# A change to a kernel

A Trainium2 kernel in raw Bass. Each change is traced through the code before it is run; then its result is given, and at the end why.

## The inputs

From the reference program:

~~~python
D_MODEL = 2048
BATCH = 1
SEQ = 512
DEPTH = 2
DEC_BATCH = 8
DEC_SEQ = 4
PAST_LEN = 512
PAGE_SIZE = 128
F32 = jnp.float32
GROUP_W = D_MODEL // 4
RET_HEADS = 4
RET_DV = GROUP_W // RET_HEADS
RET_DK = RET_DV // 2
RET_CHUNK = 128
SB_HEADS = 4
SB_HD = GROUP_W // SB_HEADS
SB_BLOCK = 128
DSA_HEADS = 4
DSA_HD = GROUP_W // DSA_HEADS
IDX_HEADS = 8
IDX_HD = 64
DSA_TOPK_MAX = 256
DSA_BLOCK = 128
DSA_CACHE_W = 2 * DSA_HD + IDX_HD
RW_HD = 64
RW_HEADS = GROUP_W // RW_HD
RW_DECAY_LORA = 96
RW_A_LORA = 96
SHIFT_W = 3 * GROUP_W + RW_DECAY_LORA + RW_A_LORA
RW_LN_EPS = 64e-5
NORM_EPS = 1e-6
ROPE_BASE = 10000.0
IN_COLS = sum(n for _, n in COL_SIZES)
kernel_name = 'hybrid_ret_sb_dsa_rwkv7_step'
_drawn_inputs = setup_inputs
def setup_inputs(seed: int = 0) -> dict:
    key = jax.random.key(seed)
    ks = jax.random.split(key, 24)
    n_pages = PAST_LEN // PAGE_SIZE
    n_used = DEC_BATCH * n_pages
    n_pool = n_used + max(1, n_used // 4)
    nrm = lambda k, s, sc: sc * jax.random.normal(k, s, F32)
    x_prompt = nrm(ks[0], (BATCH, SEQ, D_MODEL), 1.0)
    x_sample = nrm(ks[1], (DEC_BATCH, DEC_SEQ, D_MODEL), 1.0)
    cache_sb_kv = nrm(ks[2], (DEPTH, n_pool, PAGE_SIZE, 2, SB_HEADS, SB_HD), 1.0)
    cache_dsa = nrm(ks[3], (DEPTH, n_pool, PAGE_SIZE, DSA_CACHE_W), 1.0)
    state_ret = nrm(ks[4], (DEPTH, DEC_BATCH, RET_HEADS, RET_DK, RET_DV), 0.5)
    state_wkv = nrm(ks[5], (DEPTH, DEC_BATCH, RW_HEADS, RW_HD, RW_HD), 0.3)
    state_shift = nrm(ks[6], (DEPTH, DEC_BATCH, SHIFT_W), 1.0)
    page_table = jax.random.permutation(ks[7], n_pool)[:n_used].reshape(DEC_BATCH, n_pages).astype(jnp.int32)
    norm_g = 1.0 + nrm(ks[8], (DEPTH, D_MODEL), 0.02)
    w_in = nrm(ks[9], (DEPTH, D_MODEL, IN_COLS), D_MODEL ** -0.5)
    shift_mu = jax.random.uniform(ks[10], (DEPTH, SHIFT_W), F32)
    rw_w0 = jax.random.uniform(ks[11], (DEPTH, GROUP_W), F32, -3.0, 0.0)
    rw_w2 = nrm(ks[12], (DEPTH, RW_DECAY_LORA, GROUP_W), 0.5 * RW_DECAY_LORA ** -0.5)
    rw_a0 = nrm(ks[13], (DEPTH, GROUP_W), 0.1)
    rw_a2 = nrm(ks[14], (DEPTH, RW_A_LORA, GROUP_W), 0.5 * RW_A_LORA ** -0.5)
    rw_kk = 0.85 + nrm(ks[15], (DEPTH, GROUP_W), 0.05)
    rw_ka = 1.0 + nrm(ks[16], (DEPTH, GROUP_W), 0.05)
    rw_rk = nrm(ks[17], (DEPTH, RW_HEADS, RW_HD), 0.1)
    rw_lnx_w = 1.0 + nrm(ks[18], (DEPTH, GROUP_W), 0.02)
    rw_lnx_b = nrm(ks[19], (DEPTH, GROUP_W), 0.01)
    w_out = nrm(ks[20], (DEPTH, D_MODEL, D_MODEL), D_MODEL ** -0.5)
    final_g = 1.0 + nrm(ks[21], (D_MODEL,), 0.02)
    return {'x_prompt': x_prompt, 'x_sample': x_sample, 'cache_sb_kv': cache_sb_kv, 'cache_dsa': cache_dsa,
            'state_ret': state_ret, 'state_wkv': state_wkv, 'state_shift': state_shift, 'page_table': page_table,
            'norm_g': norm_g, 'w_in': w_in, 'shift_mu': shift_mu, 'rw_w0': rw_w0, 'rw_w2': rw_w2,
            'rw_a0': rw_a0, 'rw_a2': rw_a2, 'rw_kk': rw_kk, 'rw_ka': rw_ka, 'rw_rk': rw_rk,
            'rw_lnx_w': rw_lnx_w, 'rw_lnx_b': rw_lnx_b, 'w_out': w_out, 'final_g': final_g}
def setup_inputs(seed=0):
    import zlib
    import numpy as np
    out = dict(_drawn_inputs(seed))
    spreads = {}
    factors = {'rw_kk': 3.144, 'rw_lnx_w': 6.727, 'rw_lnx_b': 24.228, 'final_g': 7.618}
    for name, (base, spread) in spreads.items():
        noise = np.random.default_rng([zlib.crc32(name.encode()), seed]).standard_normal(out[name].shape)
        drawn = base * np.exp(spread * noise) if base else spread * noise
        out[name] = jnp.asarray(drawn.astype(out[name].dtype))
    for name, factor in factors.items():
        out[name] = (out[name] * factor).astype(out[name].dtype)
    return out
~~~

## The kernel

This version passes the check below. Parts that the changes do not touch are left out, as marked.

~~~python
from contextlib import ExitStack, contextmanager
import numpy as np
import concourse.bass as bass
from concourse import mybir
F32 = mybir.dt.float32
F32R = mybir.dt.float32r
I32 = mybir.dt.int32
ALU = mybir.AluOpType
ACT = mybir.ActivationFunctionType
AX = mybir.AxisListType
P = 128
D = 2048
KT = D // P
DEPTH = 2
NP = 512
NB = 8
DS = 4
NS = NB * DS
NT = NP + NS
QB = NP // P
TT = QB + 1
PAST = 512
PAGES = PAST // P
POOL = 40
GW = 512
DSA_W = 320
SHIFT_W = 1728
# ... lines 28 to 30 left out
C = 64
NC = NP // C
H8 = 8
# ... lines 34 to 46 left out
PRM_ROWS = ROW_MU + 14
def constants():
    f = np.float32
    at, parts = {}, []
    def add(name, a):
        a = np.asarray(a, f).reshape(len(a), -1)
        full = np.zeros((P, a.shape[1]), f)
        full[: len(a)] = a
        at[name] = (sum(x.shape[1] for x in parts), a.shape[1])
        parts.append(full)
# ... lines 57 to 67 left out
    add("ret_mask_s", np.stack([np.where(same & (dt >= 0), np.exp(np.maximum(dt, 0) * g), 0) for g in LOG_G], 1))
    qdec = np.zeros((P, 2, 4)); kdec = np.zeros((P, 2, 4))
    qdec[:, 0] = np.exp((i[:, None] + 1) * LOG_G); kdec[:, 0] = np.exp((P - 1 - i[:, None]) * LOG_G)
    qdec[:NS, 1] = np.exp((t[:, None] % DS + 1) * LOG_G); kdec[:NS, 1] = np.exp((DS - 1 - t[:, None] % DS) * LOG_G)
    add("qdec", qdec); add("kdec", kdec)
    pos = np.zeros((P, TT), f)
    for a in range(QB):
        pos[:, a] = a * P + i
    pos[:NS, QB] = PAST + t % DS
    inv = (1.0 / (10000.0 ** (np.arange(32, dtype=f) / f(32)))).astype(f)
    ang = (pos[:, :, None] * inv).astype(f).astype(np.float64)
    add("cos", np.cos(ang)); add("sin", np.sin(ang))
    add("cosk", np.cos(ang) * 0.125); add("sink", np.sin(ang) * 0.125)
    add("seq_of", (t[:, None] // DS == np.arange(NB)[None]))
    add("before_s", same & (t[:, None] < t[None]))
    add("dsa_neg", np.where(i[None] <= i[:, None], 0, NEG))
    row = np.arange(P) % NS
# ... lines 85 to 94 stand in the diff
AT, TABLE = constants()
@contextmanager
def stage(nc, signals):
    with nc.Block() as block:
        yield block
    nc.gpsimd.sem_clear(range(signals[0].num, signals[-1].num + 1))
    nc.all_engine_barrier()
class Steps:
    def __init__(self, engine, sem):
        self.engine, self.sem, self.n = engine, sem, 0
    def __call__(self, instruction):
# ... lines 106 to 110 left out
    def then(self, instruction):
        self(instruction)
        self.wait()
class Loads:
    def __init__(self, engine, sem):
        self.engine, self.sem, self.n = engine, sem, 0
# ... lines 117 to 162 left out
def scope(nc, ctx):
    def sb(name, shape, dt=F32):
        return ctx.enter_context(nc.sbuf_tensor(name, shape, dt))
    def ps(name, shape):
        return ctx.enter_context(nc.psum_tensor(name, shape, F32))
    return sb, ps
def turn(nc, k, name, jobs):
    turned, kept_v, kept_s = k.signals[:3]
    R = 4
    with ExitStack() as ctx:
        _, ps = scope(nc, ctx)
        banks = ps(f"{name}_banks", [P, R, 512])
        with stage(nc, k.signals) as block:
            @block.tensor
            def _(pe):
                for n, (pieces, _) in enumerate(jobs):
# ... lines 179 to 182 left out
                    for piece in pieces:
                        rows, cols = piece.shape
                        last = pe.transpose(banks[0:cols, n % R, at:at + rows], piece, k.c("ident")[0:rows, 0:rows])
                        at += rows
                    last.then_inc(turned, 1)
            def copies(engine, copy, kept, odd):
                for n, (_, outs) in enumerate(jobs):
                    if n % 2 != odd:
                        continue
                    engine.wait_ge(turned, n + 1)
# ... lines 193 to 196 left out
            def _(dve):
                copies(dve, dve.tensor_copy, kept_v, 0)
            @block.scalar
            def _(act):
                copies(act, act.copy, kept_s, 1)
HALF_K = KT // 2
# ... lines 203 to 209 left out
def project(nc, k, l, name, weights, tiles, source, keep, gates=()):
# ... lines 211 to 215 left out
    with ExitStack() as ctx:
        _, ps = scope(nc, ctx)
        psum = ps(f"{name}_psum", [P, 2, 2, 512])
        with stage(nc, k.signals) as block:
            @block.sync
            def _(sp):
                for u in range(pieces):
                    col, width, twice = tiles[u // 2]
                    half = slice(HALF_K * (u % 2), HALF_K * (u % 2) + HALF_K)
                    if u >= 4:
                        sp.wait_ge(parted, u - 3)
                    dst = k.raw[:, u % 4, :, :]
                    if twice:
                        sp.dma_start(dst[:, :, 0:width], w_l[:, half, col:col + width]).then_inc(loaded[u % 4], 16)
# ... lines 230 to 314 left out
        sb, _ = scope(nc, ctx)
# ... lines 316 to 319 left out
            def _(act):
                for t in range(KT):
                    act.copy(hi[:, t, :], k.mixT[:, t, :]).then_inc(rounded, 1)
            @block.vector
            def _(dve):
                for t in range(KT):
                    dve.wait_ge(rounded, t + 1)
                    dve.tensor_tensor(lo[:, t, :], k.mixT[:, t, :], hi[:, t, :], ALU.subtract)
        weight_buffers(k, "out", sb)
        project(nc, k, l, "out", k.w_out, [(P * i, P, False) for i in range(KT)], (hi, lo), None)
def load_x(nc, k):
    with ExitStack() as ctx:
        sb, _ = scope(nc, ctx)
        rows = sb("x_rows", [P, 2, D])
        for a in range(TT):
            n = P if a < QB else NS
            arrived, = k.signals[:1]
            with stage(nc, k.signals) as block:
                @block.sync
                def _(sp):
                    src = k.x_prompt.rearrange("b t d -> (b t) d")[a * P:a * P + n] if a < QB else k.x_sample.rearrange("b t d -> (b t) d")
                    sp.dma_start(rows[0:n, a % 2, :], src).then_inc(arrived, 16)
                    sp.wait_ge(arrived, 16)
            turn(nc, k, f"xin{a}", [([rows[0:n, a % 2, P * (4 * q + i):P * (4 * q + i + 1)] for i in range(4)],
                 [(lambda b, n=n: b[:, 0:4 * n].rearrange("p (i t) -> p i t", t=n), k.xT[:, 4 * q:4 * q + 4, a * P:a * P + n])]) for q in range(4)])
def norm(nc, k, name, gains, out):
    squared, summed, scaled, powered, logged, normed, rounded, parted = k.signals[:8]
    with ExitStack() as ctx:
        sb, ps = scope(nc, ctx)
        sq = sb(f"{name}_sq", [P, 2, NT])
        rs = sb(f"{name}_rs", [P, NT])
# ... lines 351 to 365 left out
            def _(pe):
                for t in range(KT):
                    pe.wait_ge(squared, t + 1)
                    pe.matmul(sums[:, 0, :], k.c("ones"), sq[:, t % 2, 0:NP], start=(t == 0), stop=(t == KT - 1))
                    pe.matmul(sums[:, 1, 0:NS], k.c("ones"), sq[:, t % 2, NP:NT], start=(t == 0), stop=(t == KT - 1)).then_inc(summed, 1)
# ... lines 371 to 385 left out
def load_parameters(nc, k, l):
    with ExitStack() as ctx:
        sb, _ = scope(nc, ctx)
        rows = sb("prm_rows", [PRM_ROWS, P])
        loaded, cleared = k.signals[:2]
        with stage(nc, k.signals) as block:
            @block.vector
            def _(dve):
                dve.memset(rows[:, :], 0.0).then_inc(cleared, 1)
# ... lines 395 to 416 left out
        def _(sp):
            a, b = k.x_spill.rearrange("p (k t) -> p k t", t=NT), k.xT[:, :, :]
            (sp.dma_start(b, a) if back else sp.dma_start(a, b)).then_inc(moved, 16)
            sp.wait_ge(moved, 16)
def store_y(nc, k):
    with ExitStack() as ctx:
        sb, _ = scope(nc, ctx)
        rows = sb("fg_rows", [KT, P])
# ... lines 425 to 430 left out
            def _(sp):
                sp.dma_start(rows[:, :], k.final_g.rearrange("(n p) -> n p", p=P)).then_inc(moved, 16)
                sp.wait_ge(moved, 16)
        turn(nc, k, "fgt", [([rows[:, :]], [(lambda b: b[:, 0:KT], fg[:, :])])])
        norm(nc, k, "final", fg, yT)
        for a in range(TT):
# ... lines 437 to 439 left out
            with stage(nc, k.signals) as block:
                @block.sync
                def _(sp):
                    dst = k.y_prompt.rearrange("b t d -> (b t) d")[a * P:a * P + n] if a < QB else k.y_sample.rearrange("b t d -> (b t) d")
                    sp.dma_start(dst, y[0:n, :]).then_inc(moved, 16)
                    sp.wait_ge(moved, 16)
# ... lines 446 to 448 left out
        def _(dve):
            for i in range(3):
                dve.tensor_tensor(k.mixT[:, first + i, :], k.mixT[:, first + i, :], k.ft[:, g + i, :], ALU.mult)
        @block.gpsimd
        def _(pool):
            pool.tensor_tensor(k.mixT[:, first + 3, :], k.mixT[:, first + 3, :], k.ft[:, g + 3, :], ALU.mult)
# ... lines 455 to 459 left out
    ft = k.ft
    with ExitStack() as ctx:
        sb, ps = scope(nc, ctx)
# ... lines 463 to 466 left out
        state = sb("ret_state", [P, 2, 2 * P])
# ... lines 468 to 476 left out
        turned, loaded = k.signals[:2]
# ... lines 478 to 529 left out
        scored, masked, made, kept, grown, carried, stored = k.signals[:7]
# ... lines 531 to 561 left out
                def _(act):
                    for c in range(QB):
                        act.wait_ge(made, c + 1)
                        act.copy(k.mixT[:, 0:4, c * P:c * P + P], p_out[:, c % 2, :].rearrange("p (h t) -> p h t", h=4)).then_inc(kept, 1)
# ... lines 566 to 588 left out
        scored, masked, made, grown, spread, advanced, copied, stored = k.signals[:8]
# ... lines 590 to 618 left out
                def _(act):
                    act.wait_ge(made, 1)
                    act.copy(k.mixT[:, 0:4, NP:NT], p_out[:, 0:4 * NS].rearrange("p (h t) -> p h t", h=4)).then_inc(copied, 1)
# ... lines 622 to 653 left out
    squared, summed, scaled, powered, normed, logged = k.signals[:6]
    with ExitStack() as ctx:
        _, ps = scope(nc, ctx)
# ... lines 657 to 669 left out
            def _(pe):
                for i in range(4):
                    pe.wait_ge(squared, i + 1)
                    pe.matmul(sums[:, i % 2, 0, :], k.c("ones"), k.scratch[:, i % 2, 0:NP], start=True, stop=True)
                    pe.matmul(sums[:, i % 2, 1, 0:NS], k.c("ones"), k.scratch[:, i % 2, NP:NT], start=True, stop=True).then_inc(summed, 1)
# ... lines 675 to 684 left out
    ft = k.ft
    with ExitStack() as ctx:
        sb, ps = scope(nc, ctx)
# ... lines 688 to 694 left out
        scored, split, shrunk, logged, summed_up, weighted, exped, applied, kept, stored, own, stepped = k.signals[:12]
        units = [(h, b) for h in range(4) for b in range(QB)]
        starts = [sum(NP - P * c for c in range(b)) for b in range(QB + 1)]
        AREA = starts[QB]
        def blk(t, h, b, lo=0, hi=None):
# ... lines 700 to 781 left out
                            last = pool.tensor_tensor(w, w, k.c("before"), ALU.mult)
# ... lines 783 to 802 left out
                                dve.tensor_tensor(g[:, 0:P], g[:, 0:P], k.c("before"), ALU.mult).then_inc(logged, 1)
# ... lines 804 to 811 left out
    ft = k.ft
# ... lines 813 to 815 left out
        sb, ps = scope(nc, ctx)
# ... lines 817 to 826 left out
        loaded, turned, copied_s, copied_v, scored = k.signals[0:2], *k.signals[2:6]
# ... lines 828 to 837 left out
            def _(sp):
                load_pages(sp, 0, turned, PAGES)
# ... lines 840 to 870 left out
            def _(dve):
                copies(dve, dve.tensor_copy, copied_v, 0)
            @block.scalar
            def _(act):
                copies(act, act.copy, copied_s, 1)
        scaled, shrunk, missed, summed, weighted, done = k.signals[:6]
        paged = lambda t: t[:, 0:4, :]
        new = lambda t: t[0:NS, 4, :]
        z = (p_z[:, 0, :].rearrange("p (g c) -> p g c", g=4), p_z[0:NS, 1, 0:COLS])
        both = (paged, new)
# ... lines 881 to 927 left out
            def _(sp):
                load_pages(sp, 1, applied, 1)
# ... lines 930 to 942 left out
            def _(act):
                act.wait_ge(applied, NB)
                act.copy(k.mixT[:, 4:8, NP:NT], p_out[:, 0:COLS].rearrange("p (h t) -> p h t", h=4))
def take_top(dve, step, rounds, top, score, work):
    for r in range(rounds):
        src = score if r == 0 else work
# ... lines 949 to 951 left out
    ft = k.ft
    with ExitStack() as ctx:
        sb, ps = scope(nc, ctx)
# ... lines 955 to 962 left out
        stored, cleared, weighed = k.signals[:3]
        with stage(nc, k.signals) as block:
            @block.sync
            def _(sp):
                store = Loads(sp, stored)
                store(k.p_dsa[bass.ds(l, 1), 0].rearrange("a (n p) w -> p (a n) w", p=P), tm[:, 0:QB, 0:DSA_W])
                store(k.s_dsa[bass.ds(l, 1)].rearrange("a n t w -> (a n t) w"), tm[0:NS, QB, 0:DSA_W])
                store.wait()
            @block.gpsimd
            def _(pool):
                pool.memset(ikz[64:128, 0, :], 0.0)
                pool.memset(ikz[0:64, 1, :], 0.0)
            @block.vector
            def _(dve):
                for r in range(2):
                    dve.tensor_copy(ikz[64 * r:64 * r + 64, r, :], ft[64 * r:64 * r + 64, 6, 0:NP])
                dve.tensor_scalar(tm[:, 0:QB, 320:328], tm[:, 0:QB, 320:328], 8 ** -0.5, None, ALU.mult)
                dve.tensor_scalar(tm[0:NS, QB, 320:328], tm[0:NS, QB, 320:328], 8 ** -0.5, None, ALU.mult)
# ... lines 981 to 984 left out
    ft = k.ft
    with ExitStack() as ctx:
        sb, ps = scope(nc, ctx)
# ... lines 988 to 990 left out
        top = sb("dsa_top", [P, 8])
# ... lines 992 to 999 left out
        multiplied, rectified, added, looked, biased, exped, normed, turned, copied, applied, kept, own = k.signals[:12]
# ... lines 1001 to 1098 left out
def sparse_samples(nc, k, l, tm):
    ft = k.ft
    WIDE = PAST + NS
    cache = k.cache_dsa.rearrange("l n t w -> (l n) t w")
    with ExitStack() as ctx:
        sb, ps = scope(nc, ctx)
# ... lines 1105 to 1119 left out
            def _(pool):
                pool.memset(iq[:, :, :, :, :], 0.0)
                pool.memset(qs[:, :, :, :], 0.0).then_inc(zeroed, 1)
# ... lines 1123 to 1131 left out
                dve.tensor_tensor(wx[:, :, :], k.c("spread")[0:NS].rearrange("p (s c) -> p s c", s=NB),
                                  wv[:, :].unsqueeze(2).to_broadcast([NS, NB, P]), ALU.mult)
        with ExitStack() as inner:
# ... lines 1135 to 1209 left out
            top = sb2("dss_top", [P, 2, 8])
# ... lines 1211 to 1216 left out
            own, biased, exped, normed, turned, copied, loaded0, loaded1, applied = k.signals[:9]
# ... lines 1218 to 1246 left out
                def _(act):
                    act.wait_ge(biased, 1)
                    act.activation(logit[:, :], logit[:, :], ACT.Exp, bias=small[:, 0:1], accum_out=small[:, 1:2]).then_inc(exped, 1)
                    act.wait_ge(applied, NB)
                    act.copy(k.mixT[:, 8:12, NP:NT], p_out[:, 0:P].rearrange("p (h t) -> p h t", h=4))
# ... lines 1252 to 1266 left out
R_SLOT, WL_SLOT, K_SLOT, V_SLOT, AL_SLOT, RG_SLOT = 0, 4, 5, 9, 13, 14
# ... lines 1268 to 1271 left out
        sb, _ = scope(nc, ctx)
        k.bonus = sb("rw_bonus", [P, 4, NT])
        k.kr = sb("rw_kr", [P, 4, NC, 2, C])
        k.bk = sb("rw_bk", [P, 4, NC, 2, C])
        k.ends = sb("rw_ends", [P, 4, NC])
# ... lines 1277 to 1284 left out
def token_shift(nc, k, l):
    ft = k.ft
    with ExitStack() as ctx:
        sb, _ = scope(nc, ctx)
        rows = sb("ts_rows", [NB, SHIFT_W])
# ... lines 1290 to 1296 left out
            def _(sp):
                sp.dma_start(rows[:, :], k.state_shift[bass.ds(l, 1)].rearrange("a n w -> (a n) w")).then_inc(loaded, 16)
                sp.wait_ge(loaded, 16)
# ... lines 1300 to 1313 left out
            def _(sp):
                store = Loads(sp, loaded)
                store(k.p_shift[bass.ds(l, 1)].rearrange("a n w -> (a n) w"), last_p[:, :])
                store(k.s_shift[bass.ds(l, 1)].rearrange("a n w -> (a n) w"), last_s[:, :])
                store.wait()
# ... lines 1319 to 1333 left out
def rwkv_vectors(nc, k, l, outer):
    ft = k.ft
    sb, _ = scope(nc, outer)
    logw = sb("rv_logw", [P, 4, NT])
    beta = sb("rv_beta", [P, 4, NT])
# ... lines 1339 to 1341 left out
    with ExitStack() as ctx:
        sb2, ps = scope(nc, ctx)
# ... lines 1344 to 1349 left out
            def _(sp):
                load = Loads(sp, loaded)
                load(lora[:, 0, :], k.rw_w2[bass.ds(l, 1)].rearrange("a r c -> (a r) c"))
                load(lora[:, 1, :], k.rw_a2[bass.ds(l, 1)].rearrange("a r c -> (a r) c"))
# ... lines 1354 to 1392 left out
        squared, summed, bounded, inverted, stepped, logged = k.signals[:6]
        with stage(nc, k.signals) as block:
            @block.vector
            def _(dve):
                step = Steps(dve, stepped)
                for i in range(4):
# ... lines 1399 to 1404 left out
                    dve.wait_ge(summed, 2 * i + 1)
# ... lines 1406 to 1410 left out
                    dve.wait_ge(summed, 2 * i + 2)
# ... lines 1412 to 1415 left out
            def _(pe):
                for i in range(4):
                    for u in range(2):
# ... lines 1419 to 1423 left out
                        pe.matmul(prod[:, u, 1, 0:NS], k.c("head_ones"), tmp[:, u, NP:NT], start=True, stop=True).then_inc(summed, 1)
            @block.scalar
            def _(act):
                for i in range(4):
                    act.wait_ge(bounded, 2 * i + 2)
                    inverse_root(act, logged, tmp[:, 0, :], scale=KK_SCALE, at=i).then_inc(inverted, 1)
        lam = sb2("rv_lam", [P, 2, NP])
        exps = sb2("rv_exps", [P, 2, 3, NP])
        summed, shifted, exped, used, ended = k.signals[:5]
        with stage(nc, k.signals) as block:
            @block.vector
            def _(dve):
                for i in range(5):
                    if i < 4:
# ... lines 1438 to 1440 left out
                        dve.tensor_tensor_scan(lam[:, i % 2, :], k.c("chunk_in"), w, 0.0, ALU.mult, ALU.add).then_inc(summed, 1)
                        dve.wait_ge(summed, i + 1)
                        dve.tensor_tensor(tmp[:, i % 2, 0:NP], lam[:, i % 2, :], w, ALU.subtract).then_inc(shifted, 1)
                    if i >= 1:
# ... lines 1445 to 1452 left out
                        dve.tensor_copy(k.ends[:, j, :], up[:, :, C - 1]).then_inc(used, 1)
            @block.scalar
            def _(act):
                for i in range(4):
                    if i >= 2:
                        act.wait_ge(used, i - 1)
                    act.wait_ge(summed, i + 1)
# ... lines 1460 to 1465 left out
def rwkv_samples(nc, k, l):
    HALF = 32
    with ExitStack() as ctx:
        sb, _ = scope(nc, ctx)
        rows = sb("rs_rows", [NS, 6, GW])
# ... lines 1471 to 1473 left out
        state = sb("rs_state", [P, HALF, C])
# ... lines 1475 to 1477 left out
        other = sb("rs_other", [P, DS, HALF])
# ... lines 1479 to 1482 left out
        with stage(nc, k.signals) as block:
            @block.sync
            def _(sp):
                sp.dma_start(k.sample_rows, rows[:, :, :].rearrange("p v c -> p (v c)")).then_inc(stored, 16)
# ... lines 1487 to 1501 left out
            def _(dve):
# ... lines 1503 to 1508 left out
                S, Z = state[:, :, :], tmp[:, :, :]
                for t in range(DS):
# ... lines 1511 to 1513 left out
                    step.then(dve.tensor_tensor(Z, sa[:, :].unsqueeze(2).to_broadcast([P, HALF, C]), over_i(t, 5), ALU.mult))
                    step.then(dve.tensor_tensor(S, S, Z, ALU.add))
                    dve.wait_ge(grown, t + 1)
                    step.then(dve.tensor_tensor(S, S, outer[:, :, :], ALU.add))
                    step.then(dve.tensor_tensor(Z, S, over_i(t, 0), ALU.mult))
                    step.then(dve.tensor_reduce(y[:, t, :], Z, AX.X, ALU.add))
            @block.gpsimd
            def _(pool):
                pool.wait_ge(stepped, 3)
                for t in range(DS):
                    if t >= 1:
                        pool.wait_ge(stepped, 3 + 8 * (t - 1) + 6)
                    pool.tensor_tensor(outer[:, :, :], mine[:, t, :].unsqueeze(2).to_broadcast([P, HALF, C]),
                                       vec[:, t, 2, :].unsqueeze(1).to_broadcast([P, HALF, C]), ALU.mult).then_inc(grown, 1)
# ... lines 1528 to 1701 stand in the diff
                store = Loads(sp, k.signals[0])
                for h in range(H8):
                    r = h % 2
                    store(k.p_wkv[bass.ds(l, 1), 0, h].rearrange("a i j -> (a i) j"), outT[C * r:C * r + C, h // 2, C * r:C * r + C])
                store.wait()
            @block.vector
            def _(dve):
                dve.tensor_copy(ft[:, R_SLOT:R_SLOT + 4, NP:NT], k.y_sample_t[:, :, :])
def rwkv_out(nc, k):
    ft = k.ft
    with ExitStack() as ctx:
        sb, ps = scope(nc, ctx)
        sq = sb("ro_sq", [P, NT])
        sums = ps("ro_sums", [P, 2, 2, 512])
        summed, centered, squared, scaled, powered, stepped, logged = k.signals[:7]
        halves = ((0, NP, 0), (NP, NT, 1))
        with stage(nc, k.signals) as block:
            @block.tensor
            def _(pe):
                for i in range(4):
# ... lines 1722 to 1725 left out
                    last.then_inc(summed, 1)
# ... lines 1727 to 1729 left out
                    last.then_inc(summed, 1)
            @block.scalar
            def _(act):
                for i in range(4):
                    act.wait_ge(scaled, 2 * i + 2)
                    inverse_root(act, logged, sq[:, :], at=i).then_inc(powered, 1)
            @block.vector
            def _(dve):
                step = Steps(dve, stepped)
                for i in range(4):
                    y, out = ft[:, R_SLOT + i, :], k.mixT[:, 12 + i, :]
                    dve.wait_ge(summed, 2 * i + 1)
# ... lines 1742 to 1745 left out
                    dve.wait_ge(summed, 2 * i + 2)
# ... lines 1747 to 1762 left out
        sb, _ = scope(nc, ctx)
        k.signals = [ctx.enter_context(nc.semaphore(f"signal_{i}")) for i in range(24)]
# ... lines 1765 to 1777 left out
            def _(sp):
                load = Loads(sp, arrived)
                load(k.table[:, :], k.consts)
                load(k.pages[:, :], k.page_table.rearrange("a b -> (a b)").unsqueeze(0))
                load.wait()
            @block.vector
            def _(dve):
                dve.memset(k.mixT[:, :, :], 0.0)
# ... lines 1786 to 1817 left out
                        def _(sp):
                            sp.dma_start(probe[bass.ds(l, 1)].rearrange("a p n -> (a p) n"), k.mixT[:, :, :].rearrange("p k t -> p (k t)")).then_inc(moved, 16)
                            sp.wait_ge(moved, 16)
# ... lines 1821 to 1839 left out
    for name, shape in OUTPUTS:
# ... lines 1841 to 1844 left out
~~~

## The check

Each version is built for the chip and then run in the instruction-level simulator with its race detector on. The run must end, and the outputs must be finite and agree with the reference within bounds. A version can fail by a data race, a semaphore race, a deadlock, NaN or inf, wrong values, a read of memory that it has not written, or a refusal by the build. The simulator fills memory that was never written with NaN and refuses most reads of bytes that still belong to an earlier tile.

## Change 1, to the kernel above

~~~diff
--- before.py
+++ after.py
@@ -85,10 +85,12 @@
     add("dsa_neg_s", np.where((row[:, None] // DS == t[None] // DS) & (t[None] <= row[:, None]), 0, NEG))
     rt = np.arange(NS) % DS
     add("spread", (rt[:, None, None] == row[None, None] % DS) & (np.arange(NB)[None, :, None] == row[None, None] // DS))
-    j = np.arange(C)
-    half = np.concatenate([j[:, None] < j[None], j[:, None] <= j[None]], 1)
-    add("wy_mask", np.concatenate([half, half], 0))
-    add("block16", j[:, None] // 16 == j[None] // 16)
+    j, u = i[:, None] % C, np.arange(C)[None]
+    add("eye2", j == u)
+    add("block_before", (j < u) & (j // 16 == u // 16))
+    add("block_earlier", j // 16 < u // 16)
+    add("chunk_before", j < u)
+    add("chunk_upto", j <= u)
     add("chunk_in", np.broadcast_to(np.arange(NP) % C != 0, (P, NP)))
     add("half0", (i % 2 == 0)[:, None]); add("half1", (i % 2 == 1)[:, None])
     return at, np.concatenate(parts, 1)
@@ -1528,174 +1530,225 @@
         turn(nc, k, "rsy", [([yrow[:, P * i:P * i + P] for i in range(4)], [(side_by_side(NS, 4), k.y_sample_t[:, :, :])])])
 def rwkv_chunks(nc, k, l):
     ft = k.ft
+    UNITS = 8
     with ExitStack() as ctx:
         sb, ps = scope(nc, ctx)
-        state = sb("rc_state", [P, 4, P])
-        vpad = sb("rc_vpad", [P, 4, 2 * C])
-        bkz = sb("rc_bkz", [P, 2, 4, 2 * C])
-        gm = sb("rc_gm", [P, H8, 2 * C])
-        bkt = sb("rc_bkt", [P, H8, P])
-        uvz = sb("rc_uvz", [P, H8, C])
-        uv = sb("rc_uv", [P, H8, C])
-        names = "n_block n_blockT n_rest n_restT n2 n2T n4 n4T n8T d1 d2 d3 d4 d4T r rT r1 r2T q1 invT x ys".split()
-        m = {n: sb(f"rc_{n}", [C, H8, C]) for n in names}
+        state = sb("rc_state", [P, 2, 4, P])
+        x_diag, u_diag = sb("rc_x", [P, 4, P]), sb("rc_u", [P, 4, P])
+        diag = {n: sb(f"rc_{n}", [P, UNITS, P]) for n in "beta k v_rows k_kappa beta_rows k_rows inv even odd".split()}
+        spare = ft[:, WL_SLOT:V_SLOT, :].rearrange("p s t -> p (s t)")
+        for i, n in enumerate(("kappa", "restT")):
+            diag[n] = spare[:, UNITS * P * i:UNITS * P * (i + 1)].rearrange("p (u t) -> p u t", t=P)
+        diag["v"] = diag["inv"]
+        for n, buf in (("blockT", "even"), ("block", "odd"), ("n2", "even"), ("n2T", "odd"), ("n4", "beta"), ("n4T", "k"),
+                       ("n8T", "even"), ("d", "odd"), ("r", "k"), ("r2T", "beta"), ("q", "even")):
+            diag[n] = diag[buf]
+        flat = {n: sb(f"rc_{n}", [P, UNITS, C]) for n in "block blockT n2 n2T n4T d dT restT rT r1 beta_r k_r".split()}
         banks = ExitStack()
         _, ps = scope(nc, banks)
-        p_g = ps("rc_p_g", [P, 2, 512])
-        pa, pb, pc, pd, px, py = (ps(f"rc_p{i}", [P, 512]) for i in range(6))
-        top = lambda t: t[0:C, :].rearrange("p (h c) -> p h c", h=H8)
-        eye = k.c("ident")[0:C, 0:C].unsqueeze(1).to_broadcast([C, H8, C])
-        blk = k.c("block16")[0:C].unsqueeze(1).to_broadcast([C, H8, C])
-        cleared, = k.signals[:1]
-        with stage(nc, k.signals) as block:
-            @block.vector
-            def _(dve):
-                for t in (state, bkz, uvz):
-                    dve.memset(t[:], 0.0)
-                dve.memset(vpad[:, :, 0:C], 0.0)
-                dve.tensor_copy(vpad[:, :, C:2 * C], ft[:, V_SLOT:V_SLOT + 4, 0:C])
-        made, by_v, by_s, by_p, padded = k.signals[:5]
-        for c in range(NC):
+        p_beta, p_k = ps("rc_p_beta", [P, 2, 512]), ps("rc_p_k", [P, 2, 512])
+        p4, p5, p6, p7 = (ps(f"rc_p{i}", [P, 512]) for i in range(4, 8))
+        p0, p1, p2, p3 = p_beta[:, 0, :], p_beta[:, 1, :], p_k[:, 0, :], p_k[:, 1, :]
+        wide = lambda t: t[:, :, :].rearrange("p b (u t) -> p (b u) t", t=P)
+        units = lambda t: t[:, :].rearrange("p (u t) -> p u t", t=C)
+        pairs = lambda t: t[:, :].rearrange("p (j f) -> p j f", j=4)
+        mask = lambda name: k.c(name).unsqueeze(1).to_broadcast([P, UNITS, C])
+        eye = mask("eye2")
+        LOW, UP = slice(0, C), slice(C, P)
+        with stage(nc, k.signals) as block:
+            @block.vector
+            def _(dve):
+                dve.memset(state[:], 0.0)
+                for n in ("beta", "k", "v_rows", "k_kappa", "beta_rows"):
+                    dve.memset(diag[n][:], 0.0)
+            @block.gpsimd
+            def _(pool):
+                for n in ("k_rows", "inv", "even", "odd", "kappa", "restT"):
+                    pool.memset(diag[n], 0.0) if n in ("kappa", "restT") else pool.memset(diag[n][:], 0.0)
+        made, by_v, by_s, by_p = k.signals[:4]
+        def spread(copy, dst, src):
+            for rows in (LOW, UP):
+                out = dst[rows, :, rows]
+                last = copy(out if len(src.shape) == 3 else out.rearrange("p (q j) t -> p q j t", q=2), src[rows])
+            return last
+        for c in range(0, NC, 2):
+            both = lambda t, u: t[:, :, c:c + 2, u, :].rearrange("p j q t -> p q j t")
             with stage(nc, k.signals) as block:
                 @block.tensor
                 def _(pe):
                     done = Steps(pe, made)
-                    def heads(out, lhs, rhs):
-                        for h in range(H8):
-                            last = pe.matmul(out[0:C, C * h:C * h + C], lhs[:, h, :], rhs[:, h, :], start=True, stop=True)
-                        return last
-                    for j in range(4):
-                        src = vpad[:, j, :] if c == 0 else ft[:, V_SLOT + j, C * (c - 1):C * (c + 1)]
-                        last = pe.transpose(pd[:, P * j:P * j + P], src, k.c("ident"))
-                    done(last)
-                    pe.wait_ge(padded, 2)
-                    for h in range(H8):
-                        last = pe.matmul(p_g[:, h // 4, P * (h % 4):P * (h % 4) + P], bkz[:, h % 2, h // 2, :],
-                                         k.kr[:, h // 2, c].rearrange("p u t -> p (u t)"), start=True, stop=True)
-                    done(last)
+                    def products(out, left, right):
+                        for u in range(UNITS):
+                            last = pe.matmul(out[:, C * u:C * u + C], left[:, u, :], right[:, u, :], start=True, stop=True)
+                        done(last)
+                    def turned(out, left):
+                        for u in range(UNITS):
+                            last = pe.matmul(out[:, C * u:C * u + C], left[:, u, :], k.c("eye2"), start=True, stop=True)
+                        done(last)
+                    def summed(out, q, n, terms):
+                        for j in range(4):
+                            for i, (left, right) in enumerate(terms):
+                                last = pe.matmul(out[:, n * j:n * j + n], left(j), right(j), start=(i == 0), stop=(i == len(terms) - 1))
+                        done(last)
+                    def against(out, left):
+                        for u in range(UNITS):
+                            last = pe.matmul(out[:, u // 4, P * (u % 4):P * (u % 4) + P], left[:, u, :],
+                                             k.kr[:, u % 4, c + u // 4].rearrange("p x t -> p (x t)"), start=True, stop=True)
+                        done(last)
+                    pe.wait_ge(by_v, 1)
+                    against(p_beta, diag["beta"])
+                    pe.wait_ge(by_s, 1)
+                    against(p_k, diag["k"])
+                    pe.wait_ge(by_p, 1)
+                    turned(p6, diag["v"])
                     pe.wait_ge(by_v, 2)
-                    for h in range(H8):
-                        last = pe.transpose(pa[0:C, C * h:C * h + C], gm[0:C, h, 0:C], k.c("ident")[0:C, 0:C])
-                    done(last)
-                    for h in range(H8):
-                        last = pe.transpose(p_g[:, h // 4, P * (h % 4):P * (h % 4) + P], bkz[:, h % 2, h // 2, :], k.c("ident"))
-                    done(last)
+                    turned(p7, diag["blockT"])
+                    pe.wait_ge(by_v, 4)
+                    products(p4, diag["blockT"], flat["block"])
+                    pe.wait_ge(by_s, 3)
+                    products(p5, diag["block"], flat["blockT"])
                     pe.wait_ge(by_v, 5)
-                    pe.wait_ge(by_p, 2)
-                    done(heads(pb, m["n_blockT"], m["n_block"]))
-                    done(heads(pc, m["n_block"], m["n_blockT"]))
-                    pe.wait_ge(by_v, 6)
-                    pe.wait_ge(by_s, 2)
-                    done(heads(pa, m["n2T"], m["n2"]))
-                    done(heads(pb, m["n2"], m["n2T"]))
-                    done(heads(pc, m["n2T"], m["d1"]))
-                    pe.wait_ge(by_v, 8)
-                    pe.wait_ge(by_s, 3)
-                    done(heads(pa, m["n4"], m["n4T"]))
-                    done(heads(pb, m["n4T"], m["d2"]))
-                    pe.wait_ge(by_v, 9)
-                    pe.wait_ge(by_s, 4)
-                    done(heads(pc, m["n8T"], m["d3"]))
+                    turned(p6, diag["beta"])
+                    turned(p7, diag["k"])
+                    pe.wait_ge(by_v, 7)
+                    pe.wait_ge(by_s, 5)
+                    products(p4, diag["n2T"], flat["n2"])
+                    products(p5, diag["n2"], flat["n2T"])
                     pe.wait_ge(by_v, 10)
-                    done(heads(pa, m["n_restT"], m["d4"]))
-                    done(heads(pb, m["d4"], m["n_restT"]))
-                    for h in range(H8):
-                        last = pe.transpose(pc[0:C, C * h:C * h + C], m["d4"][:, h, :], k.c("ident")[0:C, 0:C])
-                    done(last)
-                    for j in range(4):
-                        pe.matmul(px[0:C, P * j:P * j + P], k.kr[:, j, c, 0, :], state[:, j, :], start=(j == 0), stop=False, skip_group_check=True)
-                    for h in range(H8):
-                        last = pe.matmul(px[0:C, C * h:C * h + C], gm[:, h, 0:C], uvz[:, h, :], start=False, stop=(h == H8 - 1), skip_group_check=True)
-                    done(last)
-                    pe.wait_ge(by_v, 12)
+                    products(p0, diag["n2T"], flat["d"])
+                    pe.wait_ge(by_v, 11)
                     pe.wait_ge(by_s, 6)
-                    done(heads(pd, m["r"], m["rT"]))
-                    pe.wait_ge(by_s, 7)
-                    done(heads(pa, m["r2T"], m["r1"]))
+                    products(p1, diag["n4"], flat["n4T"])
                     pe.wait_ge(by_v, 13)
-                    done(heads(pb, m["q1"], m["d4T"]))
+                    products(p4, diag["n4T"], flat["d"])
                     pe.wait_ge(by_v, 14)
                     pe.wait_ge(by_s, 8)
-                    done(heads(pc, m["invT"], m["x"]))
-                    pe.wait_ge(by_v, 15)
-                    for j in range(4):
-                        pe.matmul(py[0:C, P * j:P * j + P], k.kr[:, j, c, 1, :], state[:, j, :], start=(j == 0), stop=False, skip_group_check=True)
-                    for h in range(H8):
-                        last = pe.matmul(py[0:C, C * h:C * h + C], gm[:, h, C:2 * C], uv[:, h, :], start=False, stop=(h == H8 - 1), skip_group_check=True)
-                    done(last)
-                    for h in range(H8):
-                        last = pe.matmul(pd[:, C * h:C * h + C], bkt[:, h, :], uv[:, h, :], start=True, stop=True)
-                    done(last)
+                    products(p5, diag["n8T"], flat["d"])
+                    pe.wait_ge(by_v, 17)
+                    products(p6, diag["restT"], flat["d"])
                     pe.wait_ge(by_s, 9)
-                    for j in range(4):
-                        last = pe.transpose(pa[:, C * j:C * j + C], m["ys"][:, 2 * j:2 * j + 2, :].rearrange("p h i -> p (h i)"), k.c("ident")[0:C, 0:C])
-                    done(last)
+                    products(p7, diag["d"], flat["restT"])
+                    turned(p0, diag["d"])
+                    pe.wait_ge(by_v, 20)
+                    pe.wait_ge(by_s, 10)
+                    products(p1, diag["r"], flat["rT"])
+                    def x_products(q):
+                        s = state[:, q, :, :]
+                        summed(p2, q, P, ((lambda j: diag["kappa"][:, 4 * q + j, :], lambda j: s[:, j, :]),
+                                          (lambda j: diag["k_kappa"][:, 4 * q + j, :], lambda j: diag["v_rows"][:, 4 * q + j, :])))
+                    pe.wait_ge(by_p, 2)
+                    x_products(0)
+                    pe.wait_ge(by_v, 22)
+                    pe.wait_ge(by_s, 11)
+                    products(p4, diag["r2T"], flat["r1"])
+                    pe.wait_ge(by_v, 23)
+                    products(p5, diag["q"], flat["dT"])
+                    for q in range(2):
+                        if q == 0:
+                            pe.wait_ge(by_v, 24)
+                            pe.wait_ge(by_s, 13)
+                        else:
+                            pe.wait_ge(by_v, 27)
+                            x_products(1)
+                            pe.wait_ge(by_s, 15)
+                        summed(p3, q, P, ((lambda j: diag["inv"][:, 4 * q + j, :], lambda j: x_diag[:, j, :]),))
+                        pe.wait_ge(by_v, 25 if q == 0 else 28)
+                        summed(p7, q, P, ((lambda j: diag["beta_rows"][:, 4 * q + j, :], lambda j: u_diag[:, j, :]),
+                                          (lambda j: diag["k_rows"][:, 4 * q + j, :], lambda j: diag["v_rows"][:, 4 * q + j, :])))
+                        summed(p6, q, C, ((lambda j: state[:, q, j, :], lambda j: k.kr[:, j, c + q, 1, :]),
+                                          (lambda j: u_diag[:, j, :], lambda j: flat["beta_r"][:, 4 * q + j, :]),
+                                          (lambda j: diag["v_rows"][:, 4 * q + j, :], lambda j: flat["k_r"][:, 4 * q + j, :])))
                 @block.gpsimd
                 def _(pool):
-                    for r in range(2):
-                        pool.tensor_copy(bkz[64 * r:64 * r + 64, r, :, :], k.bk[64 * r:64 * r + 64, :, c].rearrange("p j u t -> p j (u t)")).then_inc(padded, 1)
-                    pool.wait_ge(by_v, 2)
-                    pool.tensor_tensor(m["n_blockT"][:], gm[0:C, :, 0:C], blk, ALU.mult).then_inc(by_p, 1)
-                    pool.wait_ge(by_p, 1)
-                    pool.tensor_tensor(m["n_restT"][:], gm[0:C, :, 0:C], m["n_blockT"][:], ALU.subtract).then_inc(by_p, 1)
+                    done = Steps(pool, by_p)
+                    v = ft[:, V_SLOT:V_SLOT + 4, C * c:C * c + 2 * C].rearrange("p j (q t) -> p q j t", q=2)
+                    done(spread(pool.tensor_copy, diag["v"], v))
+                    done(spread(pool.tensor_copy, diag["kappa"], both(k.kr, 0)))
                 @block.scalar
                 def _(act):
                     done = Steps(act, by_s)
-                    def keep(n, out, src):
+                    def keep(n, dst, src):
                         act.wait_ge(made, n)
-                        done(act.copy(out, src))
-                    act.wait_ge(made, 4)
-                    done(act.copy(bkt[:, :, :], p_g[:, :, :].rearrange("p b (h f) -> p (b h) f", h=4)))
-                    keep(6, m["n2T"][:], top(pc))
-                    keep(8, m["n4T"][:], top(pb))
-                    keep(10, m["n8T"][:], top(pa))
-                    keep(14, m["rT"][:], top(pb))
-                    keep(15, m["d4T"][:], top(pc))
-                    keep(17, m["r2T"][:], top(pd))
-                    keep(16, m["x"][:], top(px))
-                    keep(21, m["ys"][:], top(py))
-                    act.wait_ge(made, 23)
-                    done(act.copy(ft[:, R_SLOT:R_SLOT + 4, C * c:C * c + C], pa[:, 0:4 * C].rearrange("p (j t) -> p j t", j=4)))
+                        done(spread(act.copy, dst, units(src)))
+                    done(spread(act.copy, diag["k"], both(k.bk, 1)))
+                    keep(3, diag["v_rows"], p6)
+                    keep(4, diag["block"], p7)
+                    keep(6, diag["n2T"], p5)
+                    done(act.copy(flat["n2T"][:], units(p5)))
+                    keep(9, diag["n4"], p4)
+                    keep(7, diag["beta_rows"], p6)
+                    keep(12, diag["n8T"], p1)
+                    keep(8, diag["k_rows"], p7)
+                    keep(15, diag["r"], p6)
+                    act.wait_ge(made, 18)
+                    done(act.copy(diag["r2T"][UP, :, UP], units(p1)[UP]))
+                    act.wait_ge(made, 19)
+                    done(act.copy(x_diag[:], pairs(p2)))
+                    act.wait_ge(made, 21)
+                    done(act.copy(diag["inv"][UP, :, UP], units(p5)[UP]))
+                    for q in range(2):
+                        if q == 1:
+                            act.wait_ge(made, 25)
+                            done(act.copy(x_diag[:], pairs(p2)))
+                        act.wait_ge(made, 24 + 4 * q)
+                        done(act.copy(ft[:, R_SLOT:R_SLOT + 4, C * (c + q):C * (c + q + 1)], p6[:, 0:4 * C].rearrange("p (j t) -> p j t", j=4)))
                 @block.vector
                 def _(dve):
                     done = Steps(dve, by_v)
+                    def combine(dst, src, other, op):
+                        for rows in (LOW, UP):
+                            last = dve.tensor_tensor(dst[rows, :, rows], src[rows], other[rows], op)
+                        return last
+                    kappas, rs = (lambda t: wide(t)[:, :, 0:C]), (lambda t: wide(t)[:, :, C:P])
+                    done(spread(dve.tensor_copy, diag["beta"], both(k.bk, 0)))
                     dve.wait_ge(made, 1)
-                    dve.tensor_copy(uvz[C:P, :, :], pd[C:P, :].rearrange("p (h i) -> p h i", h=H8))
-                    done(dve.tensor_copy(uv[C:P, :, :], pd[C:P, :].rearrange("p (h i) -> p h i", h=H8)))
-                    dve.wait_ge(made, 2)
-                    for b in range(2):
-                        last = dve.tensor_tensor(gm[:, 4 * b:4 * b + 4, :], p_g[:, b, :].rearrange("p (h t) -> p h t", h=4),
-                                                 k.c("wy_mask").unsqueeze(1).to_broadcast([P, 4, 2 * C]), ALU.mult)
-                    done(last)
-                    dve.wait_ge(made, 3)
-                    done.then(dve.tensor_tensor(m["n_block"][:], top(pa), blk, ALU.mult))
-                    done(dve.tensor_tensor(m["n_rest"][:], top(pa), m["n_block"][:], ALU.subtract))
-                    done(dve.tensor_tensor(m["d1"][:], m["n_block"][:], eye, ALU.add))
-                    dve.wait_ge(made, 5)
-                    done(dve.tensor_copy(m["n2"][:], top(pb)))
-                    dve.wait_ge(made, 7)
-                    done(dve.tensor_copy(m["n4"][:], top(pa)))
-                    dve.wait_ge(made, 9)
-                    done.then(dve.tensor_tensor(m["d2"][:], top(pc), m["d1"][:], ALU.add))
+                    done(combine(diag["blockT"], kappas(p_beta), mask("block_before"), ALU.mult))
+                    done(dve.tensor_tensor(flat["blockT"][:], kappas(p_beta), mask("block_before"), ALU.mult))
+                    dve.wait_ge(made, 4)
+                    done(dve.tensor_copy(flat["block"][:], units(p7)))
+                    done(dve.tensor_tensor(flat["d"][:], units(p7), eye, ALU.add))
+                    dve.wait_ge(made, 6)
+                    done(spread(dve.tensor_copy, diag["n2"], units(p4)))
+                    done(dve.tensor_copy(flat["n2"][:], units(p4)))
+                    done(dve.tensor_tensor(flat["restT"][:], kappas(p_beta), mask("block_earlier"), ALU.mult))
+                    done(combine(diag["restT"], kappas(p_beta), mask("block_earlier"), ALU.mult))
+                    done(dve.tensor_tensor(flat["beta_r"][:], rs(p_beta), mask("chunk_upto"), ALU.mult))
+                    dve.wait_ge(made, 10)
+                    done(dve.tensor_copy(flat["n4T"][:], units(p5)))
+                    done(spread(dve.tensor_copy, diag["n4T"], units(p5)))
                     dve.wait_ge(made, 11)
-                    done.then(dve.tensor_tensor(m["d3"][:], top(pb), m["d2"][:], ALU.add))
-                    dve.wait_ge(made, 12)
-                    done(dve.tensor_tensor(m["d4"][:], top(pc), m["d3"][:], ALU.add))
+                    done(dve.tensor_tensor(flat["d"][:], units(p0), flat["d"][:], ALU.add))
                     dve.wait_ge(made, 13)
-                    done(dve.tensor_copy(m["r"][:], top(pa)))
-                    done.then(dve.tensor_tensor(m["r1"][:], top(pa), eye, ALU.add))
+                    dve.wait_ge(by_v, 13)
+                    done(dve.tensor_tensor(flat["d"][:], units(p4), flat["d"][:], ALU.add))
+                    done(combine(diag["k_kappa"], kappas(p_k), mask("chunk_before"), ALU.mult))
+                    dve.wait_ge(made, 14)
+                    dve.wait_ge(by_v, 14)
+                    done(combine(diag["d"], units(p5), flat["d"], ALU.add))
+                    done(dve.tensor_tensor(flat["d"][:], units(p5), flat["d"][:], ALU.add))
+                    done(dve.tensor_tensor(flat["k_r"][:], rs(p_k), mask("chunk_upto"), ALU.mult))
+                    dve.wait_ge(made, 15)
+                    done(dve.tensor_tensor(flat["r1"][:], units(p6), eye, ALU.add))
+                    dve.wait_ge(made, 16)
+                    done(dve.tensor_copy(flat["rT"][:], units(p7)))
+                    dve.wait_ge(made, 17)
+                    done(dve.tensor_copy(flat["dT"][:], units(p0)))
                     dve.wait_ge(made, 18)
-                    done(dve.tensor_tensor(m["q1"][:], top(pa), m["r1"][:], ALU.add))
-                    dve.wait_ge(made, 19)
-                    done(dve.tensor_copy(m["invT"][:], top(pb)))
+                    done(dve.tensor_copy(diag["r2T"][LOW, :, LOW], units(p1)[LOW]))
                     dve.wait_ge(made, 20)
-                    done(dve.tensor_copy(uv[0:C, :, :], top(pc)))
-                    dve.wait_ge(made, 22)
-                    done.then(dve.tensor_tensor(state[:], state[:], pd[:, :].rearrange("p (j f) -> p j f", j=4), ALU.add))
-                    done(dve.tensor_tensor(state[:], state[:], k.ends[:, :, c].unsqueeze(2).to_broadcast([P, 4, P]), ALU.mult))
+                    done(combine(diag["q"], units(p4), flat["r1"], ALU.add))
+                    dve.wait_ge(made, 21)
+                    done(dve.tensor_copy(diag["inv"][LOW, :, LOW], units(p5)[LOW]))
+                    for q in range(2):
+                        dve.wait_ge(made, 22 + 4 * q)
+                        done(dve.tensor_copy(u_diag[:], pairs(p3)))
+                        dve.wait_ge(made, 23 + 4 * q)
+                        new = state[:, 1 - q, :, :]
+                        done.then(dve.tensor_tensor(new, state[:, q, :, :], pairs(p7), ALU.add))
+                        done(dve.tensor_tensor(new, new, k.ends[:, :, c + q].unsqueeze(2).to_broadcast([P, 4, P]), ALU.mult))
         banks.close()
-        outT = sb("rc_outT", [P, 4, P])
-        turn(nc, k, "rc_state", [([state[:, j, :] for j in range(4)], [(lambda b: b[:, :].rearrange("p (j f) -> p j f", j=4), outT[:, :, :])])])
+        outT = x_diag
+        turn(nc, k, "rc_state", [([state[:, 0, j, :] for j in range(4)], [(lambda b: b[:, :].rearrange("p (j f) -> p j f", j=4), outT[:, :, :])])])
         with stage(nc, k.signals) as block:
             @block.sync
             def _(sp):
~~~

### Trace

1. The diff by hunk.
- Hunk 1, `constants`: `wy_mask` and `block16` give way to `eye2`, `block_before`, `block_earlier`, `chunk_before`, `chunk_upto`, each [128, 64].
- Hunk 2, `rwkv_chunks` buffers: `state` [P,2,4,P]; `x_diag`, `u_diag`; nine `diag` tiles [P,8,128] with aliases; `kappa` and `restT` inside `ft[:, 4:9]`; twelve `flat` tiles [P,8,64]; PSUM `p_beta` (p0, p1), `p_k` (p2, p3), p4 to p7.
- Hunk 2, loop: two chunks per stage, c = 0, 2, 4, 6; semaphores `made`, `by_v`, `by_s`, `by_p`; `padded` removed.
- Hunk 2, tail: `outT = x_diag`; `turn` reads `state[:, 0]`.

2. Space and operands. PSUM: 2+2+4 = 8 banks, closed before `turn`. SBUF per partition: new 4+4+9×4+12×2 = 68 KiB; old 2+2+4+4+4+2+2+22×2+2 = 66 KiB. Growth is 2 KiB plus a table net of 320−192 = 128 columns. `spare` holds 5×544 = 2720 elements and needs 2048. It ends before `V_SLOT` = 9, which pool reads. Pool touches only SBUF. Each DVE `tensor_tensor` has one PSUM input at most, and its `rows` start on the same partition. Every `diag` buffer is zeroed in the first stage, and `stage` ends with a barrier.

3. Counts per trip, assuming the left-out `Steps.__call__` adds 1.
- `made`: 1 p_beta, 2 p_k, 3 p6, 4 p7, 5 p4, 6 p5, 7 p6, 8 p7, 9 p4, 10 p5, 11 p0, 12 p1, 13 p4, 14 p5, 15 p6, 16 p7, 17 p0, 18 p1, 19 p2, 20 p4, 21 p5, 22 p3, 23 p7, 24 p6, 25 p2, 26 p3, 27 p7, 28 p6.
- `by_v`: 1 beta, 2 diag blockT, 3 flat blockT, 4 flat block, 5 flat d, 6 diag n2, 7 flat n2, 8 flat restT, 9 diag restT, 10 beta_r, 11 flat n4T, 12 diag n4T, 13 d, 14 d, 15 k_kappa, 16 diag d, 17 d, 18 k_r, 19 r1, 20 rT, 21 dT, 22 r2T low, 23 q, 24 inv low, 25 u, 26 and 27 state, 28 u, 29 and 30 state.
- `by_s`: 1 k, 2 v_rows, 3 block, 4 diag n2T, 5 flat n2T, 6 n4, 7 beta_rows, 8 n8T, 9 k_rows, 10 r, 11 r2T up, 12 x, 13 inv up, 14 y0, 15 x, 16 y1.
- The waits `made` 22+4q, 23+4q, 24+4q and 25 match this list. All four trips have the same counts.

4. Can the waits form a cycle? PE waits `by_v` 5 before made 7; DVE step 5 needs made 4. PE waits `by_v` 7 and `by_s` 5 before made 9; both need made 6. `by_s` 8 needs made 12, 9 and 7, all before made 14. `by_s` 9 needs made 8. `by_v` 27 needs made 23. `by_s` 15 needs made 24 and 25. Each wait points backward, so no cycle appears.

5. Bank p7 after made 4. PE: `turned(p7, diag["blockT"])` writes bank p7 and raises `made` to 4.
- ACT: `keep(4, diag["block"], p7)` does `act.wait_ge(made, 4)` and then two copies from `units(p7)[LOW]` and `units(p7)[UP]`.
- DVE: `dve.wait_ge(made, 4)`, then `dve.tensor_copy(flat["block"][:], units(p7))` and `dve.tensor_tensor(flat["d"][:], units(p7), eye, ALU.add)`, over all 128 partitions.
- Does anything order these two readers? The DVE block holds no wait on `by_s` at all, and the ACT block holds no wait on `by_v`. Both are released by the same increment.
- The Trainium skill, "PSUM — Partial Sum Buffer", states that two different engines on one bank and quadrant collide, a ScalarE read against a VectorE read included, at the same or disjoint columns.
- The DVE read covers all four quadrants, so it shares them with either ACT copy. This is an unordered same-bank pair on trip c = 0. In the old code each result bank had one reader per round: ACT took pc while DVE took pb.

6. Later banks read by both engines.
- Made 15, p6: ACT `keep(15, diag["r"], p6)` and DVE `flat["r1"] = units(p6) + eye` after `wait_ge(made, 15)`. Same bank, all quadrants, no mutual wait: a second such pair.
- Made 9, p4 goes to ACT and made 10, p5 to DVE: different banks.
- Made 18, p1: ACT reads `[UP]`, DVE reads `[LOW]`. Quadrants 2–3 against 0–1, which that page says run clean. Made 21, p5 is split the same way.

7. PE overwriting a bank still being read.
- Made 7 on p6: ACT read `by_s` 2, covered by `pe.wait_ge(by_s, 3)`.
- Made 8 on p7: `by_s` 3 and `by_v` 5 are both waited.
- Made 9 and 10: `by_v` 7, `by_s` 5.
- Made 11 on p0 and 12 on p1: the `p_beta` reads end at `by_v` 10, which is waited.
- Made 13 on p4: `by_s` 6. Made 14 on p5: `by_v` 14 covers 12.
- Made 15 on p6: `by_s` 8 covers 7. Made 16 on p7: `by_s` 9.
- Made 19 on p2: `k_r` is `by_v` 18, under the wait for 20.
- Made 25 on p2: `by_s` 13 covers 12. Made 27 on p7: `by_v` 28. Made 28 on p6: `by_s` 15 covers 14.
All of these are ordered through counters.

8. Aliased SBUF buffers.
- `even`: blockT is read through made 5; DVE writes n2 after made 6. n2 is read at made 10; ACT writes n8T after made 12. n8T is read at 14; q is written after 20.
- `odd`: block is read at 6, n2T is written after 6 and read through 11; d is written after 14.
- `beta`: read at 7, n4 written after 9 and read at 12, r2T after 18.
- `k`: read at 8, n4T written after 10 and read at 13, r after 15.
- `inv`: v read at 3, inv written after 21.
All writers touch only the diagonal blocks, so the zeros persist.

9. Neighbours on DVE. Step 13 reads `flat["d"]` from step 5; it follows made 11, and PE waited `by_v` 10 before that. Steps 14 and 16 carry `wait_ge(by_v, 13)` and `wait_ge(by_v, 14)`. Step 16 reads `flat["d"]` and step 17 overwrites it with no wait between: a same-engine write after read on an in-order queue, a weaker suspicion. For q = 1, step 29 reads `state[:, 1]` from step 27, covered through made 27. Step 29 writes `state[:, 0]`, last read at made 24, before 27.

10. Values. `state` goes 0→1→0 in each stage, so `turn` reads the last state. The `summed` groups open and close per j on disjoint columns in sequence. No index slip was seen in `4 * q + j` or `c + u // 4`.

11. Weighing. No deadlock, space fault or unwritten read was found. The structural fault is step 5: ACT and DVE read bank p7 after made 4 with no order between them, on every trip, first at c = 0, and step 6 repeats it on p6. The doubt is whether the detector flags two reads of one bank; the skill counts it as a collision. The forecast is a data race, a PSUM bank conflict on p7.

Verdict before the run: it fails with a data race (chance of passing: 27 in 100).

### Result

The version failed with a data race.

~~~text
PsumBankConflict: PSUM bank conflict (core 0): Activation READ(rc_p7) and the earlier DVE READ(rc_p7) both use PSUM bank 7, partitions 0-31, and nothing orders them: the earlier instruction is DVE instruction #1055 and engine Activation is only synchronized with DVE instructions through #1052.
Prior Instruction I-16552 : DVE TensorTensor out=[dt.float32@rc_d_set:[[512, 128], [1, 512]]] in=[dt.float32@rc_p7_set:[[512, 128], [1, 512]], dt.float32@table_set+3160:[[3994, 128], [0, 8], [1, 64]]] op=AluOpType.add  update:S[signal_1]++1
Current Instruction I-16509 : ACT TensorCopy wait:S[signal_0]>=4 out=[dt.float32@rc_odd_set:[[1024, 64], [128, 8], [1, 64]]] in=[dt.float32@rc_p7_set:[[512, 64], [1, 512]]] 
~~~

## Trying a fix

Step 5 found this fault: Activation instruction I-16509 and DVE instruction I-16552 (`flat["d"]`) both read `rc_p7`, bank 7, after `signal_0` reaches 4. Activation must wait for `by_v` 5 there, and for `by_v` 19 at step 6's pair on `p6`.

~~~diff
--- before.py
+++ after.py
@@ -1673,4 +1673,5 @@
                     done(spread(act.copy, diag["k"], both(k.bk, 1)))
                     keep(3, diag["v_rows"], p6)
+                    act.wait_ge(by_v, 5)
                     keep(4, diag["block"], p7)
                     keep(6, diag["n2T"], p5)
@@ -1680,4 +1681,5 @@
                     keep(12, diag["n8T"], p1)
                     keep(8, diag["k_rows"], p7)
+                    act.wait_ge(by_v, 19)
                     keep(15, diag["r"], p6)
                     act.wait_ge(made, 18)
~~~

Each ACT copy now starts after the last DVE read of its bank. DVE steps 5 and 19 need only `made` 4 and 15 beyond earlier work, and PE needs `by_s` 3 and 10 only later, so no cycle forms. No increment is added, so every count stands. The banks p1 and p5 are read in disjoint quadrants. The remaining risk is a fault in later work that the first conflict hid, such as a same-engine write after read on `flat["d"]`. Chance of passing: 85 in 100.

The patched version failed with a data race.

~~~text
RaceCondition: Single-core race (core 0)
WRITE(rc_d) without proper synchronization with prior op READ(rc_d) which is DVE instruction #1070, but this WRITE is only synchronized with DVE instructions through #1067.
Prior Instruction I-16576 : DVE TensorTensor wait:S[signal_1]>=14 out=[dt.float32@rc_odd_set:[[1024, 64], [128, 8], [1, 64]]] in=[dt.float32@rc_p5_set:[[512, 64], [1, 512]], dt.float32@rc_d_set:[[512, 64], [1, 512]]] op=AluOpType.add 
Current Instruction I-16578 : DVE TensorTensor out=[dt.float32@rc_d_set:[[512, 128], [1, 512]]] in=[dt.float32@rc_p5_set:[[512, 128], [1, 512]], dt.float32@rc_d_set:[[512, 128], [1, 512]]] op=AluOpType.add  update:S[signal_1]++1
~~~

### A second try, on top of the first

The run shows that the bank conflict is gone and that another fault, which it hid, now shows. I-16576 is DVE instruction #1070, the first half of `combine(diag["d"], units(p5), flat["d"], ALU.add)`, which reads `rc_d`. I-16578, step 17, then writes all of `rc_d` in place. Before them stands only `dve.wait_ge(by_v, 14)`, so the write is synchronized through #1067 alone; queue order does not count as completion here. The change set this off by writing `flat["d"]` straight after `combine` without a wait. The second half of `combine` raises `by_v` to 16, so the repair waits for 16 before the write. A wait there keeps both results and all counts. No other printed same-engine overwrite lacks a wait or a handshake through PE.

~~~diff
--- before.py
+++ after.py
@@ -1728,4 +1728,5 @@
                     dve.wait_ge(by_v, 14)
                     done(combine(diag["d"], units(p5), flat["d"], ALU.add))
+                    dve.wait_ge(by_v, 16)
                     done(dve.tensor_tensor(flat["d"][:], units(p5), flat["d"][:], ALU.add))
                     done(dve.tensor_tensor(flat["k_r"][:], rs(p_k), mask("chunk_upto"), ALU.mult))
~~~

The increment to 16 comes from the second half of `combine`, and the DVE queue is in order, so the wait should cover both halves' reads of `rc_d`. DVE waits only for work already issued, so no deadlock arises, and no count moves. Later overwrites of `state`, `u_diag` and the shared buffers follow `made` values behind the needed `by_v` waits. What remains is a numerical slip or a hidden fault in the later part of the stage. Chance of passing: 86 in 100.

The patched version passed the check.

The run confirms that the patched version passes, though it was not run on a chip. It does not prove the `p6` wait, which no run tested alone. The patch removes both reported faults and gives up the overlap of ACT's copies with DVE's reads. The wait for `by_v` 16 is what the check asks for; no run shows that a chip would overwrite `rc_d` before the earlier read on the same in-order queue is done. "Before them stands only `dve.wait_ge(by_v, 14)`" is false: `dve.wait_ge(made, 14)` stands there too, but PE raises that count without waiting for `by_v` 16.

## Why change 1 failed

The first rule comes from the first message and from the Trainium skill, "PSUM — Partial Sum Buffer": two engines on one bank and quadrant collide, reads against reads included. A chip is harmed when the reads overlap in time, with `PSUM_COLLISION` and mostly wrong data.

The second rule comes from the second message: the check wants a DVE overwrite ordered by a wait or an explicit drain after an earlier DVE read of the same bytes. Before the change, `d1` to `d4` were separate tiles, so none of these sums overwrote its own input.

The trace in hindsight. Step 5 decided the first fault, and step 9 named the second as a weaker suspicion. The forecast listed the first alone, so mending only that was not enough.

The doubt in step 11 is settled, since the detector flags two reads of one bank. The messages do not name the trip; c = 0 is likely.

Step 3 rested on the left-out `Steps.__call__`, and `update:S[signal_1]++1` bears it out. The 5×544 in step 2 rested on the unprinted shape of `ft`.

The patched version orders the p6 pair of step 6 and the overwrite of `flat["d"]` of step 9. The overwrite did fail the check once the first conflict was gone.

To carry over. When a raw Bass change evacuates one PSUM result into two layouts using ScalarE and VectorE, list the readers of each bank per producer increment. Two engines reading the same bank and quadrant must be ordered, for example by a wait between them, through a third engine or by a barrier like the one that ends `stage`; or the clash is avoided, for example by one of them reading an SBUF copy. When separate tiles are folded into one updated in place, see that each overwrite is ordered after the earlier reads, those of its own engine included, by a wait for them, by an explicit drain where the reads are its own engine's, or by a wait on another engine that itself waited for them.
